# A change to a kernel

A Trainium2 kernel in raw Bass. Each change is traced through the code before it is run; then its result is given, and at the end why.

## The inputs

From the reference program:

~~~python
D_MODEL = 1024
BATCH = 1
SEQ = 256
DEPTH = 1
CHUNK = 64
HEAD_DIM = 64
N_RWKV_HEADS = 8
N_FOX_HEADS = 8
D_RWKV = N_RWKV_HEADS * HEAD_DIM
D_FOX = N_FOX_HEADS * HEAD_DIM
D_MIX = D_RWKV + D_FOX
DECAY_LORA = 64
AAA_LORA = 64
GATE_LORA = 128
R_OFF = 0
K_OFF = D_RWKV
V_OFF = 2 * D_RWKV
WD_OFF = 3 * D_RWKV
AD_OFF = WD_OFF + DECAY_LORA
GD_OFF = AD_OFF + AAA_LORA
RWKV_COLS = GD_OFF + GATE_LORA
FOX_COLS = 4 * D_FOX + N_FOX_HEADS
D_IN = RWKV_COLS + FOX_COLS
Q_BLOCK = 128
N_EXPERTS = 32
TOP_K = 4
D_EXPERT = D_MODEL
SWIGLU_ALPHA = 1.702
SWIGLU_LIMIT = 7.0
EXPERT_BLOCK = 256
NORM_EPS = 1e-6
GN_EPS = 64e-5
N_MOD = 6
kernel_name = 'hybrid_rwkv7_fox_moe_adaln_block'
_drawn_inputs = setup_inputs
def setup_inputs(seed: int = 0):
    key = jax.random.key(seed)
    ks = jax.random.split(key, 32)
    f32 = jnp.float32
    L = DEPTH
    nrm = lambda k, shape, s: jax.random.normal(k, shape, f32) * s
    gain = lambda k, shape: 1.0 + 0.05 * jax.random.normal(k, shape, f32)
    return {
        'x': nrm(ks[0], (BATCH, SEQ, D_MODEL), 1.0),
        'c': nrm(ks[1], (BATCH, D_MODEL), 1.0),
        'w_ada': nrm(ks[2], (L, D_MODEL, N_MOD * D_MODEL), D_MODEL ** -0.5),
        'b_ada': nrm(ks[3], (L, N_MOD * D_MODEL), 0.02),
        'norm1_g': gain(ks[4], (L, D_MODEL)),
        'w_in': nrm(ks[5], (L, D_MODEL, D_IN), D_MODEL ** -0.5),
        'mu_shift': jax.random.uniform(ks[6], (L, RWKV_COLS), f32),
        'w0': jax.random.uniform(ks[7], (L, D_RWKV), f32, -6.0, -1.0),
        'w2': nrm(ks[8], (L, DECAY_LORA, D_RWKV), 0.5 * DECAY_LORA ** -0.5),
        'a0': nrm(ks[9], (L, D_RWKV), 0.5),
        'a2': nrm(ks[10], (L, AAA_LORA, D_RWKV), AAA_LORA ** -0.5),
        'g2': nrm(ks[11], (L, GATE_LORA, D_RWKV), GATE_LORA ** -0.5),
        'k_k': 0.85 + nrm(ks[12], (L, D_RWKV), 0.05),
        'k_a': gain(ks[13], (L, D_RWKV)),
        'r_k': nrm(ks[14], (L, N_RWKV_HEADS, HEAD_DIM), 0.1),
        'gn_w': gain(ks[15], (L, D_RWKV)),
        'gn_b': nrm(ks[16], (L, D_RWKV), 0.02),
        'b_f': jax.random.uniform(ks[17], (L, N_FOX_HEADS), f32, 1.0, 5.0),
        'q_norm_g': gain(ks[18], (L, HEAD_DIM)),
        'k_norm_g': gain(ks[19], (L, HEAD_DIM)),
        'o_norm_g': gain(ks[20], (L, HEAD_DIM)),
        'w_out': nrm(ks[21], (L, D_MIX, D_MODEL), D_MIX ** -0.5),
        'norm2_g': gain(ks[22], (L, D_MODEL)),
        'w_router': nrm(ks[23], (L, D_MODEL, N_EXPERTS), D_MODEL ** -0.5),
        'b_router': nrm(ks[24], (L, N_EXPERTS), 0.01),
        'w_gate_up': nrm(ks[25], (L, N_EXPERTS, D_MODEL, 2 * D_EXPERT), D_MODEL ** -0.5),
        'b_gate_up': nrm(ks[26], (L, N_EXPERTS, 2 * D_EXPERT), 0.02),
        'w_down': nrm(ks[27], (L, N_EXPERTS, D_EXPERT, D_MODEL), D_EXPERT ** -0.5),
        'b_down': nrm(ks[28], (L, N_EXPERTS, D_MODEL), 0.02),
        'final_g': gain(ks[29], (D_MODEL,)),
    }
def setup_inputs(seed=0):
    import zlib
    import numpy as np
    out = dict(_drawn_inputs(seed))
    spreads = {}
    factors = {'gn_w': 2.972,
     'gn_b': 4.077,
     'q_norm_g': 4.365,
     'k_norm_g': 4.3,
     'b_router': 3.106,
     'b_gate_up': 6.822,
     'b_down': 8.0}
    for name, (base, spread) in spreads.items():
        noise = np.random.default_rng([zlib.crc32(name.encode()), seed]).standard_normal(out[name].shape)
        drawn = base * np.exp(spread * noise) if base else spread * noise
        out[name] = jnp.asarray(drawn.astype(out[name].dtype))
    for name, factor in factors.items():
        out[name] = (out[name] * factor).astype(out[name].dtype)
    return out
~~~

## The kernel

This version passes the check below. Parts that the changes do not touch are left out, as marked.

~~~python
import concourse.bass as bass
from concourse import mybir
from contextlib import ExitStack
F32 = mybir.dt.float32
F32R = mybir.dt.float32r
BF16 = mybir.dt.bfloat16
I32 = mybir.dt.int32
I8 = mybir.dt.int8
U32 = mybir.dt.uint32
ALU = mybir.AluOpType
ACT = mybir.ActivationFunctionType
AX = mybir.AxisListType
P = 128
D = 1024
KT = D // P
T = 256
TT = T // P
# ... lines 18 to 20 left out
NC = 512
# ... lines 22 to 24 left out
NE = 32
TOPK = 4
CT = 4
CAP = P // CT
# ... lines 29 to 31 left out
NI = NE + T * TOPK // CAP
# ... lines 33 to 44 left out
SUM_BANK = (4, 7, 0, 1)
# ... lines 46 to 62 left out
def build(nc, x, c, w_ada, b_ada, norm1_g, w_in, mu_shift, w0, w2, a0, a2, g2, k_k, k_a, r_k, gn_w,
# ... lines 64 to 66 left out
    with ctx:
        sems = {}
        def S(name):
            if name not in sems:
                sems[name] = ctx.enter_context(nc.semaphore(name))
            return sems[name]
# ... lines 73 to 84 left out
        both = Region((nc.sbuf_base + 63) // 64 * 64)
        raw = both("raw", [P, RING, KT, NC])
        ident = both("ident", [P, P])
        items = both("items", [1, NI + 3], I32)
        n_items = both("n_items", [1, 2], I32)
        last_item = both("last_item", [1, NE], I32)
        first_item = both("first_item", [1, NE + 1], I32)
        hback = place("hback", [P, P], F32, both.at)[0]
        pos = both("pos", [P, TT, NE])
        gates = both("gates", [P, TT, NE])
        slots = both("slots", [P, CAP])
# ... lines 96 to 114 left out
        onehot = moe("onehot", [P, TT, CAP])
        bias_i = moe("bias_i", [P, 4, 4])
        late = moe.at
        spare = moe("spare", [P, 1])
        ones = moe("ones", [P, P])
# ... lines 120 to 217 left out
        x1 = at_slot(4, "x1", [P, TT, D])
# ... lines 219 to 228 left out
        gT = at_slot(9, "gT", [P, T])
        rt = Region(base + 17 * SLOT)
        brt = rt("brt", [P, NE])
        logits = rt("logits", [P, TT, NE + TOPK])
        others = rt("others", [P, TT, NE + TOPK])
        top8 = rt("top8", [P, TT, 8])
        texp = rt("texp", [P, TT, NE])
        tsum = rt("tsum", [P, TT])
        shprod = rt("shprod", [P, KT, NE])
        sel = rt("sel", [P, TT, NE])
        nblk = rt("nblk", [P, NE])
        ends = rt("ends", [P, NE + 1])
# ... lines 241 to 245 left out
        isum = rt("isum", [P, 1])
# ... lines 247 to 259 left out
        bank = [ctx.enter_context(nc.psum_tensor(f"bank{i}", [P, NC], F32)) for i in range(8)]
# ... lines 261 to 272 left out
        def used(n):
# ... lines 274 to 276 left out
            return {'ada': (S("ada_used"), 2 * KT + 2 * j + 2), 'out': (S("wo_mm"), 3 + j)}[kind]
# ... lines 278 to 294 left out
        def gu_src(e, v):
            return gu_view[bass.ds(e, 1), :, v:v + 1, :].rearrange("e p v n -> (e p) (v n)")
        def gu_half(e, u):
            return gu_view[bass.ds(e, 1), :, u // 2:u // 2 + 1, u % 2 * 2 * D:(u % 2 + 1) * 2 * D].rearrange("e p v n -> (e p) (v n)")
        def dn_src(e, u, n=1):
            return dn_view[bass.ds(e, 1), :, u // 2:u // 2 + 1, u % 2 * 2 * D:(u % 2 + n) * 2 * D].rearrange("e p a n -> (e p) (a n)")
# ... lines 301 to 342 left out
        def _(sp):
            sp.dma_start(x_sb[:, :, :], x[0].rearrange("(t p) n -> p t n", p=P)).then_inc(S("x_in"), 16)
            for k in range(KT):
# ... lines 346 to 363 left out
            for k in range(KT):
# ... lines 365 to 372 left out
            for v in range(KT // 2):
# ... lines 374 to 378 left out
            sp.wait_ge(S("pr_ready"), NH)
            load_dn(sp, 1, 2, 1)
            for n, u in enumerate((0, 2)):
                sp.wait_ge(S("half_used"), n + 1)
                load_dn(sp, 0, u, 0)
            sp.wait_ge(S("mixf_ready"), 3)
            load_gu_half(sp, 1, 3, 1)
# ... lines 386 to 394 stand in the diff
                load_gu_half(sp, 1, u, 1)
            sp.wait_ge(S("items_ready"), 3)
            def next_gu(e, before, p):
                for v in range(KT // 2):
                    sp.wait_ge(*gu_done(before, 2 * v + 1))
                    load_gu(sp, e + 1, v, p)
            def next_dn(e, before, p):
# ... lines 402 to 405 left out
            before = sp.value_load(last_item[0:1, 0:1], min_val=0, max_val=NI)
            next_gu(1, before, 0)
            with sp.Fori(1, NE // 2 - 1) as q:
                for p in range(2):
                    e = 2 * q + p
                    before = sp.value_load(last_item[0:1, bass.ds(e - 2, 1)], min_val=0, max_val=NI)
                    next_dn(e, before, p)
                    before = sp.value_load(last_item[0:1, bass.ds(e - 1, 1)], min_val=0, max_val=NI)
                    next_gu(e, before, 1 - p)
            before = sp.value_load(last_item[0:1, NE - 4:NE - 3], min_val=0, max_val=NI)
            next_dn(NE - 2, before, 0)
            before = sp.value_load(last_item[0:1, NE - 3:NE - 2], min_val=0, max_val=NI)
            next_gu(NE - 2, before, 1)
            next_dn(NE - 1, before, 1)
            before = sp.value_load(last_item[0:1, NE - 2:NE - 1], min_val=0, max_val=NI)
# ... lines 421 to 428 left out
        def _(pool):
            made = [0]
            def step(ins):
                made[0] += 1
                ins.then_inc(S("pool_step"), 1)
                pool.wait_ge(S("pool_step"), made[0])
# ... lines 435 to 438 left out
            step(g.memset(ident[:, :], 0.0))
            keep(ident[:, :], [[-1, P]], 0, 1, ALU.not_equal, 1.0)
            step(g.memset(csw[:, :, :], 0.0))
            step(g.memset(selm[:, :], 0.0))
            g.memset(ones[:, :], 1.0).then_inc(S("consts"), 1)
# ... lines 444 to 451 left out
            for half in range(2):
                rows = slice(half * HD, half * HD + HD)
                step(g.tensor_copy(hsum[:, half:half + 1], blk[:, half * HD:half * HD + 1]))
                step(g.tensor_copy(identd[rows, :], ident[rows, rows]))
            step(g.memset(hsum[:, 2:CAP], 0.0))
            step(g.tensor_scalar(center[:, :], blk[:, :], -1.0 / HD, None, ALU.mult))
            g.tensor_tensor(center[:, :], center[:, :], ident[:, :], ALU.add).then_inc(S("consts"), 1)
# ... lines 459 to 471 left out
            g.iota(slots[:, :], pattern=[[1, CAP]], base=1, channel_multiplier=0,
                   allow_small_or_imprecise_dtypes=True).then_inc(S("consts"), 1)
            pool.wait_ge(S("ada_used"), KT + 6)
            g.memset(LR[:, :, :, :], 0.0).then_inc(S("LR_zero"), 1)
            pool.wait_ge(S("ada_used"), 2 * KT)
            for t in (Td, TdT):
                g.tensor_copy(t[:, :, :], identd[:, :].unsqueeze(1).to_broadcast([P, NU, BLK])).then_inc(S("T_ident"), 1)
# ... lines 479 to 483 left out
            for part in range(4):
                hs = slice(2 * part, 2 * part + 2)
                mask = causal[:, :].unsqueeze(1).to_broadcast([P, 2, P])
# ... lines 487 to 494 left out
            pool.dma_start(x1[:, :, :], x[0].rearrange("(t p) n -> p t n", p=P)).then_inc(S("late_in"), 16)
# ... lines 496 to 503 left out
            for q in range(CT):
                half = q // 2
                pool.dma_start(bdn[q * NE:(q + 1) * NE, :], b_down[0][:, half * NC:(half + 1) * NC]).then_inc(S("late2_in"), 16)
            for q in range(CT):
# ... lines 508 to 519 left out
            def weigh(i):
                e_i = pool.value_load(items[0:1, bass.ds(i + 1, 1)], min_val=0, max_val=NE - 1)
                pool.wait_ge(S("onehot_ready"), i + 1)
# ... lines 523 to 529 left out
            pool.wait_ge(S("items_ready"), 4)
            n_it = pool.value_load(n_items[0:1, 0:1], min_val=0, max_val=NI - NE) + NE
            pool.wait_ge(S("moe_free"), 1)
# ... lines 533 to 536 left out
        def _(act_e):
# ... lines 538 to 567 left out
            act_e.wait_ge(S("ada_used"), KT)
            a.activation(first4[:, :], bank[4][:, :], ACT.Copy).then_inc(S("quarters_ready"), 1)
# ... lines 570 to 613 left out
            a.activation(e_a[:, :, :], dtmp[:, :, :], ACT.Exp).then_inc(S("exps"), 1)
            a.activation(e_b[:, :, :], dtmp[:, :, :], ACT.Exp, scale=-1.0).then_inc(S("exps"), 1)
            take_tile(7)
            act_e.wait_ge(S("dist_ready"), 2)
            a.activation(e_c[:, :, :], dtmp[:, :, :], ACT.Exp).then_inc(S("exps"), 1)
            act_e.wait_ge(S("dist_ready"), 3)
            a.activation(cum[:, :, P:T], cum[:, :, P:T], ACT.Exp).then_inc(S("exps"), 1)
            a.activation(logd[:, :, 0:P], dtmp[:, :, 0:P], ACT.Exp).then_inc(S("exps"), 1)
            a.activation(logd[:, :, P:T], dtmp[:, :, P:T], ACT.Exp, scale=-1.0).then_inc(S("exps"), 1)
# ... lines 623 to 627 left out
            act_e.wait_ge(S("ada_used"), 2 * KT)
            a.activation(mid4[:, :], bank[4][:, :], ACT.Copy).then_inc(S("quarters_ready"), 1)
            act_e.wait_ge(S("tm_src"), 3)
            act_e.dma_start(brows[:, :], b_ada[0, 2 * D:].rearrange("(r n) -> r n", n=NC)).then_inc(S("lora_in"), 16)
            def take_tm(n):
# ... lines 633 to 636 left out
                a.activation(dst, src, ACT.Copy).then_inc(S("tm_ev"), 1)
# ... lines 638 to 646 left out
            for cc in range(TT):
                act_e.wait_ge(S("mv_mm"), cc + 1)
                dst = MVA[:, :, 0, :] if cc else MV0[:, :].rearrange("p (h v) -> p h v", h=NH)
                a.activation(dst, bank[2 + cc][:, :].rearrange("p (h v) -> p h v", h=NH), ACT.Copy).then_inc(S("mv_ev"), 1)
            take_tile(23)
            root(qkinv, 2 * T, 2)
            def take_x(s):
# ... lines 654 to 657 left out
                a.activation(XT_[rows, s % 2, :], bank[4][rows, :], ACT.Copy).then_inc(S("x_ev"), 1)
            take_x(0)
            for n in range(24, 31):
                take_tile(n)
                take_x(n - 23)
                if n == 26:
                    act_e.wait_ge(S("dist_ready"), 4)
                    a.activation(ncum[:, :], ncum[:, :], ACT.Exp).then_inc(S("exps"), 1)
# ... lines 666 to 670 left out
            def soften(h):
                act_e.wait_ge(S("smax"), h + 1)
                for t in range(TT):
                    cols = slice(0, P) if t == 0 else slice(P, 3 * P)
                    i = a.activation(pr[:, h % 2, cols], pr[:, h % 2, cols], ACT.Exp,
                                     bias=rmax[:, h % 2, t:t + 1], accum_out=rsum[:, h % 2, t:t + 1])
                i.then_inc(S("sexp"), 1)
            def take_prT(h):
# ... lines 679 to 681 left out
                a.activation(prT[:, h % 2, :], bank[5][:, 0:3 * P], ACT.Copy).then_inc(S("prT_ready"), 1)
# ... lines 683 to 688 left out
            act_e.wait_ge(S("ada_used"), 3 * KT)
            a.activation(last8[:, :], bank[3][:, :], ACT.Copy).then_inc(S("quarters_ready"), 1)
            take_prT(3)
            for n, (dst, b) in enumerate(((TMV0[:, :], 4), (TMA[:, 0:4, :, :].rearrange("p h a v -> p (h a v)"), 6),
                                          (TMA[:, 4:8, :, :].rearrange("p h a v -> p (h a v)"), 7))):
                act_e.wait_ge(S("tx_mm"), n + 1)
                a.activation(dst, bank[b][:, :], ACT.Copy).then_inc(S("tx_ev"), 1)
# ... lines 696 to 698 left out
            a.activation(Z1[:, :, :], bank[4][:, 0:T].rearrange("p (m v) -> p m v", m=NF), ACT.Copy)\
             .then_inc(S("z_ev"), 1)
            for t in range(2):
                act_e.wait_ge(S("y_mm"), 2 + t)
                a.activation(yT[:, 2 * t:2 * t + 2, :], bank[(7, 4)[t]][:, :].rearrange("p (m t) -> p m t", m=2),
                             ACT.Copy).then_inc(S("yT_ready"), 1)
# ... lines 705 to 712 left out
            a.activation(mrows[:, :], bank[0][0:NROWS, :], ACT.Copy).then_inc(S("mrows_ready"), 1)
# ... lines 714 to 723 left out
            def take_h2(t, n):
                act_e.wait_ge(S("h2_T"), 2 * t + n + 1)
                a.activation(h2T[:, 4 * n:4 * n + 4, t * P:(t + 1) * P],
                             bank[(0, 1, 6)[2 * t + n]][:, :].rearrange("p (k t) -> p k t", k=4), ACT.Copy)\
# ... lines 728 to 731 left out
            def square1(n):
                act_e.wait_ge(S("x1_ready"), n + 1)
                act_e.wait_ge(S("ss_ready"), TT + n)
                a.activation(x1q[:, :], x1[:, n // 2, n % 2 * NC:(n % 2 + 1) * NC], ACT.Square,
# ... lines 736 to 738 left out
            root2(0)
            def scale_rows(t):
                act_e.wait_ge(S("rms_ready"), 3 + 2 * t)
                act_e.wait_ge(S("h2_T"), 2 * t + 2)
                act_e.wait_ge(S("h2p_ready"), 2 * t + 2)
                a.activation(h2[t][:, :], h2[t][:, :], ACT.Copy, scale=rs2[:, t:t + 1]).then_inc(S("h2_ready"), 1)
            square1(2)
            take_h2(0, 0)
# ... lines 747 to 769 stand in the diff
                a.activation(evg[:, :], bank[5][:, :], ACT.Copy).then_inc(S("gu_ev"), 1)
            def take_xg(i):
                act_e.wait_ge(S("xg_mm"), i + 1)
                a.activation(xg[:, :], bank[3][:, 0:NQ], ACT.Copy).then_inc(S("xg_ready"), 1)
            def take_scat(i):
                act_e.wait_ge(S("st_mm"), i + 1)
                act_e.wait_ge(S("xT_ready"), i + 2)
                act_e.wait_ge(S("scattered"), i + 1)
                a.activation(scat[:, :], bank[3][:, T:2 * T], ACT.Copy).then_inc(S("scat_ready"), 1)
# ... lines 779 to 781 left out
            def item(i):
                take_gu(i)
                take_xg(i + 1)
                sigmoid(i)
                take_scat(i)
            def last_slab(e, after):
                act_e.wait_ge(S("dn_mm"), 4 * after)
# ... lines 789 to 794 stand in the diff
                i = a.activation(gate2q[rows, :], gate2[rows, j * NQ:(j + 1) * NQ], ACT.Copy, scale=1.0 / ALPHA)
            i.then_inc(S("gate2_ready"), 1)
            act_e.wait_ge(S("init_mm"), 1)
            act_e.wait_ge(S("items_ready"), 4)
            a.activation(sig[:, 0, 0, 0:1], ident[:, 0:1], ACT.Silu)
            with act_e.Fori(0, NE // 2 - 1) as q:
                after = act_e.value_load(first_item[0:1, bass.ds(2 * q, 1)], min_val=0, max_val=NI)
                for p in range(2):
                    first, e = after, 2 * q + p
                    after = act_e.value_load(first_item[0:1, bass.ds(e + 1, 1)], min_val=1, max_val=NI)
                    with act_e.Fori(first, after) as i:
                        item(i)
                    last_slab(e, after)
            after = act_e.value_load(first_item[0:1, NE - 2:NE - 1], min_val=1, max_val=NI)
            for p in range(2):
                first = after
                after = act_e.value_load(first_item[0:1, NE - 1 + p:NE + p], min_val=1, max_val=NI)
                with act_e.Fori(first, after) as i:
                    item(i)
                if p == 0:
                    last_slab(NE - 2, after)
            a.activation(spare[:, :], ident[:, 0:1], ACT.Sqrt)
            act_e.wait_ge(S("scattered"), after + 1)
            def square(n):
                t, cols = n // 2, slice(n % 2 * NC, (n % 2 + 1) * NC)
                a.activation(yq[:, cols], bank[SUM_BANK[n]][:, :], ACT.Square, accum_out=ss3[:, n:n + 1]).then_inc(S("ss_ready"), 1)
# ... lines 821 to 831 left out
        def _(dve):
            v = nc.vector
            made = [0]
            def step(ins):
                made[0] += 1
                ins.then_inc(S("dve_step"), 1)
                dve.wait_ge(S("dve_step"), made[0])
            def ts(out_, in_, s1, s2, op0, op1=None):
                return v.tensor_scalar(out_, in_, s1, s2, op0, op1) if op1 is not None \
                    else v.tensor_scalar(out_, in_, s1, None, op0)
            def stt(out_, in0, s, in1, op0, op1):
                return v.scalar_tensor_tensor(out=out_, in0=in0, scalar=s, in1=in1, op0=op0, op1=op1)
# ... lines 844 to 848 left out
            step(ts(colof('q_norm_g'), colof('q_norm_g'), HD ** -0.5, None, ALU.mult))
            dve.wait_ge(S("ss_ready"), TT)
            ts(ss[:, :], ss[:, :], 1.0 / D, NORM_EPS, ALU.mult, ALU.add).then_inc(S("ms_ready"), 1)
            dve.wait_ge(S("rms_ready"), 1)
            step(v.reciprocal(rs[:, :], rs[:, :]))
            for t in range(TT):
                ts(x_sb[:, t, :], x_sb[:, t, :], rs[:, t:t + 1], None, ALU.mult).then_inc(S("xn_ready"), 1)
# ... lines 856 to 858 left out
            v.tensor_reduce(sumsel[:, :], ident[:, :].rearrange("p (q c) -> p c q", q=CT)[:, 0:NROWS, :], AX.X,
                            ALU.add).then_inc(S("csw_ready"), 1)
            v.tensor_copy(selm[:, CT:2 * CT], ident[:, 0:P:CAP]).then_inc(S("csw_ready"), 1)
            dve.wait_ge(S("csw_ready"), 2)
            v.tensor_copy(hback[:, :].rearrange("p (h c) -> p h c", h=2),
                          sumsel[:, 0:2].unsqueeze(2).to_broadcast([P, 2, HD])).then_inc(S("hback_ready"), 1)
# ... lines 865 to 867 left out
            step(stt(modc[:, 8:16], modc[:, 8:16], 1.0, colof('norm1_g', 0, 8), ALU.add, ALU.mult))
            v.memset(ss[:, :], 0.0).then_inc(S("modc_ready"), 1)
            for k in range(4, KT):
                dve.wait_ge(S("xnT"), k // 2 + 1)
                ts(hT[:, k, :], bank[k // 2][:, (k % 2) * T:(k % 2) * T + T], modc[:, 8 + k:9 + k], modc[:, k:k + 1], ALU.mult, ALU.add)\
                    .then_inc(S("hT_rest"), 1)
            def shift(n, j):
# ... lines 875 to 877 left out
                step(tt(dtmp[:, 0:k, :], pz[:, 4 * j:4 * j + k, 0:T], pz[:, 4 * j:4 * j + k, 1:T + 1],
                        ALU.subtract))
                dst = (r_f, k_f, v_f, lora)[j]
                for t, m in enumerate(tiles):
                    i = stt(dst[:, t, :], dtmp[:, t, :], colof('mu_shift', m), pz[:, m, 1:T + 1],
# ... lines 883 to 885 left out
            def inverse(t, cols, k):
                dve.wait_ge(S("hrms"), k)
                step(v.reciprocal(t[:, 0:cols], t[:, 0:cols]))
                v.memset(spare[:, :], 0.0).then_inc(S("inv_ready"), 1)
# ... lines 890 to 894 left out
            step(ts(logd[:, :, :], logd[:, :, :], -EXPM05, None, ALU.mult))
            for m in range(NF):
                for cc in range(TT):
                    i = v.tensor_tensor_scan(cum[:, m, cc * P:(cc + 1) * P],
                                             ones[:, 0:P], logd[:, m, cc * P:(cc + 1) * P], 0.0,
# ... lines 900 to 903 left out
            tt(d1c, cumc, cumc[:, :, HD - 1:HD].to_broadcast([P, NF * TT, P]), ALU.subtract)\
# ... lines 905 to 907 left out
            tt(dtmp[:, :, :], dtmp[:, :, :], logd[:, :, :], ALU.subtract).then_inc(S("dist_ready"), 1)
            dve.wait_ge(S("exps"), 3)
            step(tt(dtmp[:, :, 0:P], cum[:, :, P:T], logd[:, :, P:T], ALU.subtract))
            tt(dtmp[:, :, P:T], cum[:, :, 0:P], cum[:, :, P - 1:P].to_broadcast([P, NF, P]), ALU.subtract)\
                .then_inc(S("dist_ready"), 1)
            dve.wait_ge(S("exps"), 6)
            dve.wait_ge(S("ada_used"), KT + 2)
            shift(1, 1)
            for m in range(NF):
                i = ts(kk_f[:, m, :], k_f[:, m, :], colof('k_k', m), None, ALU.mult)
# ... lines 918 to 920 left out
            for m in range(NF):
                i = ts(dtmp[:, m, :], a_f[:, m, :], -1.0, colof('k_a', m), ALU.add, ALU.mult)
# ... lines 923 to 925 left out
            ts(kinv[:, :], bank[2][:, 0:T], 1e-24, None, ALU.max).then_inc(S("hms"), 1)
# ... lines 927 to 955 left out
            def take_lr(us):
                for u in us:
                    dve.wait_ge(S("lr_mm"), u + 1)
                    b = bank[4 + u % 4][:, :].rearrange("p (a b t) -> p a (b t)", a=2, b=2)
                    v.copy_predicated(LR[:, u, :, :].rearrange("p (a b) t -> p a (b t)", a=2),
                                      lrmask[:, :, :].rearrange("p b t -> p (b t)").unsqueeze(1)
                                      .to_broadcast([P, 2, 2 * P]), b).then_inc(S("lr_ev"), 1)
# ... lines 963 to 982 left out
            ts(qkinv[:, :], bank[5][:, :], 1.0 / HD, NORM_EPS, ALU.mult, ALU.add).then_inc(S("hms"), 1)
# ... lines 984 to 1013 left out
            v.tensor_tensor_scan(ncum[:, :], ones[0:NH, 0:1].to_broadcast([NH, T]), fz[:, :], 0.0,
                                 ALU.mult, ALU.subtract).then_inc(S("ncum_ready"), 1)
            for s in range(4, 7):
                update(s)
            for m in range(NF):
                i = stt(bonus[:, m, :], bonus[:, m, :], colof('gn_b', m), g_f[:, m, :], ALU.add, ALU.mult)
            step(i)
            def weigh(h):
# ... lines 1022 to 1032 left out
                ts(rmax[:, h % 2, :], rmax[:, h % 2, :], -1.0, None, ALU.mult).then_inc(S("smax"), 1)
            def normalize(h):
# ... lines 1035 to 1037 left out
                ts(p_h[:, 0:P], p_h[:, 0:P], rinv[:, h % 2, 0:1], None, ALU.mult)
                ts(p_h[:, P:3 * P], p_h[:, P:3 * P], rinv[:, h % 2, 1:2], None, ALU.mult)\
# ... lines 1040 to 1055 left out
            step(ts(pf[:, 12:16, :], pf[:, 12:16, :], colof('o_norm_g'), None, ALU.mult))
# ... lines 1057 to 1064 left out
            for m in range(NF):
                dve.wait_ge(S("ysq_ready"), m // 2 + 1)
                i = stt(yT[:, m, :], bank[(7, 4)[m // 2]][:, (m % 2) * T:(m % 2) * T + T], colof('gn_w', m), g_f[:, m, :],
# ... lines 1068 to 1071 left out
            ts(yinv[:, :], bank[6][:, 0:T], 1.0 / HD, GN_EPS, ALU.mult, ALU.add).then_inc(S("hms"), 1)
# ... lines 1073 to 1086 left out
            ts(oinv[:, :], bank[0][:, 0:T], 1.0 / HD, NORM_EPS, ALU.mult, ALU.add).then_inc(S("hms"), 1)
# ... lines 1088 to 1094 left out
            stt(scale2[:, :], scale2[:, :], 1.0, n2g[:, :], ALU.add, ALU.mult).then_inc(S("scale_ready"), 1)
            dve.wait_ge(S("scale_ready"), 1)
            def add_mix(n):
# ... lines 1098 to 1101 left out
                tt(x1[:, t, cols], xtmp[:, :], x1[:, t, cols], ALU.add).then_inc(S("x1_ready"), 1)
                dve.wait_ge(S("x1_ready"), n + 1)
                tt(h2[t][:, cols], x1[:, t, cols], scale2[:, cols], ALU.mult).then_inc(S("h2p_ready"), 1)
                if n < 2:
                    dve.wait_ge(S("opened"), 2)
                    v.tensor_copy(bank[SUM_BANK[n]][:, :], x1[:, t, cols]).then_inc(S("x1_moved"), 1)
            for t in range(TT):
                v.memset(logits[:, t, NE:], NONE)
            v.memset(ends[:, 0:1], 0.0)
            add_mix(0)
            dve.wait_ge(S("shift_in"), 16 * 3)
            step(tt(shprod[:, :, :], shprod[:, :, :], shcol[:, :].unsqueeze(2).to_broadcast([P, KT, NE]), ALU.mult))
# ... lines 1114 to 1117 left out
            step(ts(ss2[:, 0:1], ss2[:, 0:1], 1.0 / D, NORM_EPS, ALU.mult, ALU.add))
            stt(ss2[:, 0:1], ss2[:, 1:2], 1.0 / D, ss2[:, 0:1], ALU.mult, ALU.add).then_inc(S("ms_ready"), 1)
# ... lines 1120 to 1128 left out
            v.tensor_copy(h2T[:, 4:KT, P:T], bank[2][:, :].rearrange("p (k t) -> p k t", k=4)).then_inc(S("h2T_last"), 1)
            v.memset(scat[:, :], 0.0).then_inc(S("scat_ready"), 1)
            dve.wait_ge(S("shw_mm"), 1)
            v.tensor_copy(shT[:, :, :], bank[5][:, 3 * NE:3 * NE + KT].rearrange("p (b q) -> p b q", b=2))
            tt(shw[:, :], bank[5][:, 2 * NE:3 * NE], brt[:, :], ALU.add)
            dve.wait_ge(S("ss_ready"), TT + 4)
            step(ts(ss2[:, 2:3], ss2[:, 2:3], 1.0 / D, NORM_EPS, ALU.mult, ALU.add))
            stt(ss2[:, 2:3], ss2[:, 3:4], 1.0 / D, ss2[:, 2:3], ALU.mult, ALU.add).then_inc(S("ms_ready"), 1)
            dve.wait_ge(S("rms_ready"), 4)
            v.reciprocal(rs2[:, 1:2], rs2[:, 1:2]).then_inc(S("rms_ready"), 1)
            dve.wait_ge(S("rms_ready"), 5)
            dve.wait_ge(S("router_mm"), 1)
            for t in range(TT):
                i = stt(logits[:, t, 0:NE], bank[3][:, t * NE:(t + 1) * NE], rs2[:, t:t + 1], shw[:, :], ALU.mult, ALU.add)
            step(i)
# ... lines 1144 to 1189 stand in the diff
            dve.wait_ge(S("items_ready"), 4)
            dve.wait_ge(S("biasT_ready"), 1)
            dve.wait_ge(S("gate2_ready"), 1)
            K = KSTEPS
            class Body:
                def __init__(self, i):
                    self.i, self.at = i, {}
                def step(self, name, ins):
                    self.at[name] = len(self.at) + 1
                    ins.then_inc(S("item_step"), 1)
                def wait(self, name):
                    dve.wait_ge(S("item_step"), self.i * K + self.at[name])
            def select(i):
                e_i = dve.value_load(items[0:1, bass.ds(i + 1, 1)], min_val=0, max_val=NE - 1)
                for t in range(TT):
                    ins = ts(onehot[:, t, :], slots[:, :], pos[:, t, bass.ds(e_i, 1)], None, ALU.is_equal)
                ins.then_inc(S("onehot_ready"), 1)
            def pick_tokens(i, body):
                body.step("slots", ts(slots[:, :], slots[:, :], float(CAP), None, ALU.add))
                body.wait("slots")
# ... lines 1210 to 1212 left out
            def pick_bias(i, body):
                e = dve.value_load(items[0:1, bass.ds(i + 1, 1)], min_val=0, max_val=NE - 1)
                body.step("bias", v.tensor_copy(bias_i[:, :, :].rearrange("p b j -> p (b j)"),
                                                biasT[:, bass.ds(e, 1), :, :].rearrange("p e b j -> p (e b j)")))
            turned = bank[2][:, :].rearrange("p (b j c) -> p b j c", b=4, j=4)
            def join(i, body):
                dve.wait_ge(S("turned"), i + 2)
                body.wait("bias")
                body.step("gate", tt(gated[:, :, :, :], turned[:, :, 0:2, :],
                                     bias_i[:, :, 0:2].unsqueeze(3).to_broadcast([P, 4, 2, CAP]), ALU.add))
                body.wait("gate")
                ts(gated[:, :, :, :], gated[:, :, :, :], LIMIT, None, ALU.min).then_inc(S("gate_ready"), 1)
                tt(ups[:, :, :, :], turned[:, :, 2:4, :],
                   bias_i[:, :, 2:4].unsqueeze(3).to_broadcast([P, 4, 2, CAP]), ALU.add).then_inc(S("tr_ev"), 1)
            def act(i, body):
                dve.wait_ge(S("tr_ev"), i + 2)
                body.step("clip", ts(ups[:, :, :, :], ups[:, :, :, :], 1.0 - LIMIT, 1.0 + LIMIT, ALU.max, ALU.min))
# ... lines 1230 to 1238 left out
            def item(i):
# ... lines 1240 to 1246 left out
                take_xT(i + 1)
                assert len(body.at) == K
            n_it = dve.value_load(n_items[0:1, 0:1], min_val=0, max_val=NI - NE) + NE
            item(0)
            with dve.Fori(1, n_it) as i:
# ... lines 1252 to 1255 left out
            def mean(t):
                dve.wait_ge(S("ss_ready"), TT + 4 + 2 * t + 2)
                step(ts(ss3[:, 2 * t:2 * t + 1], ss3[:, 2 * t:2 * t + 1], 1.0 / D, NORM_EPS, ALU.mult, ALU.add))
                stt(ss3[:, 2 * t:2 * t + 1], ss3[:, 2 * t + 1:2 * t + 2], 1.0 / D, ss3[:, 2 * t:2 * t + 1], ALU.mult, ALU.add)\
# ... lines 1260 to 1263 left out
            def finish(n):
                t, cols = n // 2, slice(n % 2 * NC, (n % 2 + 1) * NC)
                dve.wait_ge(S("ss_ready"), TT + 5 + n)
                stt(yo[:, t, cols], bank[SUM_BANK[n]][:, :], rs3[:, t:t + 1], fg[:, cols], ALU.mult, ALU.mult)\
# ... lines 1268 to 1277 left out
        def _(pe):
# ... lines 1279 to 1281 left out
            tr(bank[5][:, 0:NROW], rowv[:, :], ident[0:NROW, 0:NROW]).then_inc(S("rowsT"), 1)
            def ada_rows(k, rows, b):
                for q in range(CT):
                    i = mm(bank[b][q * CAP:(q + 1) * CAP, :], csw[:, k, :], rows[:, q * NC:(q + 1) * NC],
                           start=k == 0, stop=k == KT - 1)
                i.then_inc(S("ada_used"), 1)
            def turn_x(pair):
                for k in (2 * pair, 2 * pair + 1):
                    for t in range(TT):
                        pe.wait_ge(S("xn_ready"), t + 1)
                        i = tr(bank[k // 2][:, (k % 2) * T + t * P:(k % 2) * T + (t + 1) * P],
                               x_sb[:, t, k * P:(k + 1) * P], ident[:, :])
# ... lines 1294 to 1301 left out
            for s in range(4):
                i = mm(bank[6][:, 4 * s:4 * s + 4], first4[:, s * P:(s + 1) * P], ident[:, 0:P:CAP], start=True, stop=True)
            i.then_inc(S("col_mm"), 1)
            def project(n):
# ... lines 1306 to 1311 left out
                for n_k, k in enumerate((0, 1, 4, 5, 2, 3, 6, 7)):
# ... lines 1313 to 1316 left out
                    i = mm(bank[n % 2][0:w, 0:T], raw[:, slot_of(where_m), k, (m % 4) * P:(m % 4) * P + w], hT[:, k, :],
                           start=(n_k == 0), stop=(n_k == KT - 1))
# ... lines 1319 to 1508 left out
            def turn_probs(h):
# ... lines 1510 to 1512 left out
                for b in range(3):
                    i = tr(bank[5][:, b * P:(b + 1) * P], pr[:, h % 2, b * P:(b + 1) * P], ident[:, :])
# ... lines 1515 to 1596 left out
            mm(bank[0][0:NROWS, :], selm[:, CT:3 * CT], mid4[:, :], start=True, stop=False)
            mm(bank[0][0:NROWS, :], selm[:, 0:2 * CT], last8[:, :], start=False, stop=False)
            mm(bank[0][0:NROWS, :], ident[0:NROWS, 0:NROWS], brows[:, :], start=False, stop=True).then_inc(S("mod_mm"), 1)
# ... lines 1600 to 1613 left out
            def open_sums(ns):
                for n in ns:
                    mm(bank[SUM_BANK[n]][:, :], zero[:, 0:P], zero[:, :], start=True, stop=False).then_inc(S("opened"), 1)
            pe.wait_ge(S("consts"), 4)
            open_sums((0, 1))
# ... lines 1619 to 1626 left out
            mix_out(2, 0).then_inc(S("half_used"), 1)
            pe.wait_ge(S("inv_ready"), 4)
            back_heads(oinv, 0, (1, 0), 17)
            mix_out(3, 0).then_inc(S("half_used"), 1)
            pe.wait_ge(S("mixf_ready"), 3)
            def turn_h2(t, n):
                pe.wait_ge(S("h2p_ready"), 2 * t + n + 1)
                for k in range(4):
# ... lines 1635 to 1642 stand in the diff
                        pe.wait_ge(S("h2T_ready"), 2 + t)
                    i = mm(bank[3][:, t * NE:(t + 1) * NE], h2T[:, k, t * P:(t + 1) * P], wr[:, k, :],
                           start=(k == 0), stop=(k == KT - 1))
                return i
            for n in range(4):
                mix_out(n, 1).then_inc(S("wo_mm"), 1)
            turn_h2(0, 0)
            turn_h2(0, 1)
            pe.wait_ge(S("shw_ready"), 1)
            pe.wait_ge(S("shift_in"), 16 * 3)
            for b in range(2):
                tr(bank[5][:, 3 * NE + b * CT:3 * NE + (b + 1) * CT], shrow[:, b:2 * P:2], ident[0:CT, 0:CT])
            mm(bank[5][:, 2 * NE:3 * NE], ones[:, :], shw[:, :], start=True, stop=True).then_inc(S("shw_mm"), 1)
# ... lines 1656 to 1683 stand in the diff
                    pe.wait_ge(S("xT_ready"), i)
                    pe.wait_ge(S("scat_ready"), i)
                for t in range(TT):
                    for j in range(CT):
                        g = mm(bank[3][j * CAP:(j + 1) * CAP, 0:NQ], onehot[:, t, :],
                               h2[t][:, j * NQ:(j + 1) * NQ], start=t == 0, stop=t == TT - 1)
                g.then_inc(S("xg_mm"), 1)
            def turn_tokens(i):
                pe.wait_ge(S("xg_ready"), i + 1)
                for b in range(NQ // P):
                    g = tr(bank[3][:, b * P:(b + 1) * P], xg[:, b:NQ:2], ident[:, :])
                g.then_inc(S("xT_mm"), 1)
            def turn_gates(i):
                pe.wait_ge(S("gatehot_ready"), i + 1)
                pe.wait_ge(S("xg_ready"), i + 2)
                for t in range(TT):
                    g = tr(bank[3][:, T + t * P:T + (t + 1) * P],
                           gatehot[:, t, :, :].rearrange("p j c -> p (j c)"), ident[:, :])
                g.then_inc(S("st_mm"), 1)
            def gate_up(i, u, p, q):
                if u % 2 == 0:
                    pe.wait_ge(*gu_landed(u // 2, p, q))
                if u == 0:
                    pe.wait_ge(S("xT_ready"), i + 1)
                    pe.wait_ge(S("gu_ev"), i + 1)
                for j in range(CT):
                    g = mm(bank[5][j * CAP:(j + 1) * CAP, :], xT[:, u % 2, u // 2, :],
                           gu_slab(u, p)[:, j * NC:(j + 1) * NC], start=u == 0, stop=u == KT - 1)
                g.then_inc(S("gu_mm"), 1)
            def down(i, p, q):
                pe.wait_ge(S("aT_ready"), i + 1)
                pe.wait_ge(S("y_ev"), i + 1)
                for u in range(4):
                    if u != 1:
                        pe.wait_ge(*dn_landed(u, p, q))
                    for k in (2 * u, 2 * u + 1):
                        for j in range(CT):
                            at = (k % 2) * D + j * NQ
                            g = mm(bank[6][j * CAP:(j + 1) * CAP, 0:NQ], aT[:, k % 4, k // 4, :],
                                   dn_slab(u, p)[:, at:at + NQ], start=k == 0, stop=k == KT - 1)
                    g.then_inc(S("dn_mm"), 1)
            def turn(i):
                pe.wait_ge(S("gu_ev"), i + 2)
                pe.wait_ge(S("tr_ev"), i + 1)
                for b in range(4):
                    g = tr(bank[2][:, b * P:(b + 1) * P], evg[:, pairs(b)], ident[:, :])
                g.then_inc(S("turned"), 1)
            def scatter(i):
                pe.wait_ge(S("y_ev"), i + 2)
                pe.wait_ge(S("scat_ready"), i + 2)
                scatter_part(0, False).then_inc(S("half_scattered"), 1)
            def scatter_rest(i, last_=False):
                pe.wait_ge(S("half_scattered"), i + 2)
                scatter_part(1, last_).then_inc(S("scattered"), 1)
            def scatter_part(part, last_):
                for j in range(CT):
                    t = (j + part) % TT
                    rows = slice(j * CAP, (j + 1) * CAP)
                    o = bank[SUM_BANK[2 * t + j // 2]][:, (j % 2) * NQ:(j % 2 + 1) * NQ]
                    g = mm(o, scat[rows, t * P:(t + 1) * P], evy[rows, :], start=False, stop=last_)
                return g
# ... lines 1745 to 1753 stand in the diff
            for t in range(TT):
                for half in range(NOUT):
                    q, r = 2 * t + half, 2 * half + t
# ... lines 1757 to 1779 stand in the diff
NROWDMA = 17
def kernel(**inputs):
    import numpy as np
    import concourse.bacc as bacc
    from concourse.bass_utils import run_bass_kernel_spmd
    nc = bacc.Bacc("TRN2", target_bir_lowering=False, num_devices=1)
    arrays, args = {}, []
    for name in _INS:
# ... lines 1788 to 1797 left out
~~~

## The check

Each version is built for the chip and then run in the instruction-level simulator with its race detector on. The run must end, and the outputs must be finite and agree with the reference within bounds. A version can fail by a data race, a semaphore race, a deadlock, NaN or inf, wrong values, a read of memory that it has not written, or a refusal by the build. The simulator fills memory that was never written with NaN and refuses most reads of bytes that still belong to an earlier tile.

## Change 1, to the kernel above

~~~diff
--- before.py
+++ after.py
@@ -386,9 +386,9 @@
             for j, u in enumerate((1, 3)):
                 sp.wait_ge(*used(NS - 2 + j))
                 load_dn(sp, 0, u, 0)
-            free = {6: (S("x1_moved"), 4), 7: (S("h2p_ready"), 4), 4: (S("router_mm"), 1), 5: (S("bias_T"), 1),
+            free = {6: (S("x1_moved"), 4), 7: (S("h2p_ready"), 4), 4: (S("router_mm"), 1), 5: (S("opened"), 4),
                     2: (S("init_mm"), 1)}
-            for u in (7, 6, 4, 5, 2):
+            for u in (7, 4, 5, 6, 2):
                 if u == 2:
                     sp.wait_ge(S("gate2_ready"), 1)
                 sp.wait_ge(*free[u])
@@ -747,23 +747,22 @@
             take_h2(0, 1)
             take_h2(1, 0)
             square1(3)
+            scale_rows(0)
             act_e.wait_ge(S("ms_ready"), 3)
             a.activation(rs2[:, 1:2], ss2[:, 2:3], ACT.Sqrt).then_inc(S("rms_ready"), 1)
-            act_e.wait_ge(S("opened"), 4)
-            for n in (2, 3):
-                a.activation(bank[SUM_BANK[n]][:, :], x1[:, 1, (n - 2) * NC:(n - 1) * NC], ACT.Copy).then_inc(S("x1_moved"), 1)
+            a.activation(spare[:, :], ident[:, 0:1], ACT.Exp)
+            scale_rows(1)
             act_e.wait_ge(S("tdiff"), 1)
             a.activation(texp[:, :, :], texp[:, :, :], ACT.Exp).then_inc(S("texp_ready"), 1)
-            scale_rows(0)
-            scale_rows(1)
             act_e.wait_ge(S("bias_T"), 1)
             bT = bank[6][:, :].rearrange("p (b j e) -> p e b j", j=4, e=NE)
             for half in range(2):
                 pair = slice(2 * half, 2 * half + 2)
                 i = a.activation(biasT[:, :, :, pair], bT[:, :, :, pair], ACT.Identity, bias=float(half))
             i.then_inc(S("biasT_ready"), 1)
-            act_e.wait_ge(S("gT_mm"), 1)
-            a.activation(gT[:, :], bank[6][:, 0:T], ACT.Copy).then_inc(S("gT_ready"), 1)
+            act_e.wait_ge(S("opened"), 4)
+            for n in (2, 3):
+                a.activation(bank[SUM_BANK[n]][:, :], x1[:, 1, (n - 2) * NC:(n - 1) * NC], ACT.Copy).then_inc(S("x1_moved"), 1)
             def take_gu(i):
                 act_e.wait_ge(S("gu_mm"), 8 * i + 8)
                 act_e.wait_ge(S("turned"), i + 1)
@@ -789,6 +788,8 @@
                 load_dn(act_e, e + 1, 3, 0)
             act_e.wait_ge(S("moe_free"), 1)
             take_xg(0)
+            act_e.wait_ge(S("gT_mm"), 1)
+            a.activation(gT[:, :], bank[6][:, 0:T], ACT.Copy).then_inc(S("gT_ready"), 1)
             act_e.wait_ge(S("late2_in"), 16 * 11)
             for j in range(CT):
                 rows = slice(j * CAP, (j + 1) * CAP)
@@ -1144,46 +1145,47 @@
             for t in range(TT):
                 i = v.max(top8[:, t, :], logits[:, t, 0:NE])
             step(i)
-            tt(texp[:, :, :], logits[:, :, 0:NE], top8[:, :, 0:1].to_broadcast([P, TT, NE]), ALU.subtract)\
-                .then_inc(S("tdiff"), 1)
             step(v.memset(top8[:, :, TOPK:], NONE))
             for t in range(TT):
                 i = v.match_replace(others[:, t, :], in_to_replace=top8[:, t, :], in_values=logits[:, t, :], imm_value=TAKEN)
             step(i)
             tt(sel[:, :, :], others[:, :, 0:NE], logits[:, :, 0:NE], ALU.not_equal).then_inc(S("sel_ready"), 1)
+            tt(texp[:, :, :], logits[:, :, 0:NE], top8[:, :, 0:1].to_broadcast([P, TT, NE]), ALU.subtract)\
+                .then_inc(S("tdiff"), 1)
+            v.memset(bias_i[:, :, :], 0.0).then_inc(S("moe_free"), 1)
+            ranks = bank[2][:, 0:TT * NE].rearrange("p (t e) -> p t e", t=TT)
             dve.wait_ge(S("sel_ready"), 1)
+            dve.wait_ge(S("rank_mm"), 1)
+            step(stt(pos[:, :, 0:1], ranks[:, :, 0:1], 1.0, sel[:, :, 0:1], ALU.add, ALU.mult))
+            for t in range(TT):
+                i = ts(onehot[:, t, :], slots[:, :], pos[:, t, 0:1], None, ALU.is_equal)
+            i.then_inc(S("onehot_ready"), 1)
             dve.wait_ge(S("texp_ready"), 1)
             step(tt(texp[:, :, :], texp[:, :, :], sel[:, :, :], ALU.mult))
             step(v.tensor_reduce(tsum[:, :], texp[:, :, :], AX.X, ALU.add))
             step(v.reciprocal(tsum[:, :], tsum[:, :]))
             tt(gates[:, :, :], texp[:, :, :], tsum[:, :].unsqueeze(2).to_broadcast([P, TT, NE]), ALU.mult)\
                 .then_inc(S("sel_ready"), 1)
-            v.memset(bias_i[:, :, :], 0.0).then_inc(S("moe_free"), 1)
-            dve.wait_ge(S("rank_mm"), 1)
+            dve.wait_ge(S("rank_mm"), 2)
             step(ts(nblk[:, :], bank[5][:, 2 * NE:3 * NE], 1.0, 15.25, ALU.max, ALU.add))
             step(ts(nblk[:, :], nblk[:, :], 1.0 / CAP, ROUND, ALU.mult, ALU.add))
             step(ts(nblk[:, :], nblk[:, :], -ROUND, None, ALU.add))
             step(v.tensor_tensor_scan(ends[:, 1:NE + 1], ones[:, 0:NE], nblk[:, :], 0.0, ALU.mult, ALU.add))
-            dve.wait_ge(S("rank_mm"), 2)
-            step(stt(pos[:, :, :], ends[:, 0:NE].unsqueeze(1).to_broadcast([P, TT, NE]), float(CAP),
-                     bank[2][:, 0:TT * NE].rearrange("p (t e) -> p t e", t=TT), ALU.mult, ALU.add))
-            step(stt(pos[:, :, :], pos[:, :, :], 1.0, sel[:, :, :], ALU.add, ALU.mult))
-            for t in range(TT):
-                i = ts(onehot[:, t, :], slots[:, :], pos[:, t, 0:1], None, ALU.is_equal)
-            i.then_inc(S("onehot_ready"), 1)
+            v.tensor_copy(first_item[:, :], ends[0:1, :]).then_inc(S("items_ready"), 1)
+            ts(n_items[:, :], ends[0:1, NE:NE + 1].to_broadcast([1, 2]), float(-NE), None, ALU.add).then_inc(S("items_ready"), 1)
+            ts(last_item[:, :], ends[0:1, 1:NE + 1], -1.0, None, ALU.add).then_inc(S("items_ready"), 1)
             def take_xT(i):
                 dve.wait_ge(S("xT_mm"), i + 1)
                 tt(xT[:, :, :, :].rearrange("p b q c -> p (b q) c"),
                    bank[3][:, 0:T].rearrange("p (b q c) -> p (b q) c", b=2, q=CT),
                    shT[:, :, :].rearrange("p b q -> p (b q)").unsqueeze(2).to_broadcast([P, 2 * CT, CAP]), ALU.add)\
                     .then_inc(S("xT_ready"), 1)
+            take_xT(0)
             step(ts(icmp[:, :], ends[:, 1:NE + 1], iota_p[:, 0:1], None, ALU.is_le))
             step(v.tensor_reduce(isum[:, :], icmp[:, :], AX.X, ALU.add))
             ts(isum[:, :], isum[:, :], float(NE - 1), None, ALU.min).then_inc(S("sel_ready"), 1)
-            v.tensor_copy(first_item[:, :], ends[0:1, :]).then_inc(S("items_ready"), 1)
-            ts(n_items[:, :], ends[0:1, NE:NE + 1].to_broadcast([1, 2]), float(-NE), None, ALU.add).then_inc(S("items_ready"), 1)
-            ts(last_item[:, :], ends[0:1, 1:NE + 1], -1.0, None, ALU.add).then_inc(S("items_ready"), 1)
-            take_xT(0)
+            step(stt(pos[:, :, :], ends[:, 0:NE].unsqueeze(1).to_broadcast([P, TT, NE]), float(CAP), ranks, ALU.mult, ALU.add))
+            step(stt(pos[:, :, :], pos[:, :, :], 1.0, sel[:, :, :], ALU.add, ALU.mult))
             dve.wait_ge(S("rank_mm"), 3)
             v.tensor_copy(items[:, :], bank[2][0:1, 3 * P:3 * P + NI + 3]).then_inc(S("items_ready"), 1)
             v.memset(evy[:, :], 0.0).then_inc(S("turned"), 1)
@@ -1635,8 +1637,8 @@
                     i = tr(bank[(0, 1, 6, 2)[2 * t + n]][:, k * P:(k + 1) * P],
                            h2[t][:, (4 * n + k) * P:(4 * n + k + 1) * P], ident[:, :])
                 i.then_inc(S("h2_T"), 1)
-            def route(t):
-                for k in range(KT):
+            def route(t, ks):
+                for k in ks:
                     if (t, k) == (1, 4):
                         pe.wait_ge(S("h2T_last"), 1)
                     elif k % 4 == 0:
@@ -1656,28 +1658,22 @@
             turn_h2(1, 0)
             pe.wait_ge(S("late2_in"), 16 * 11)
             pe.wait_ge(S("x1_ready"), 4)
-            route(0)
+            route(0, range(4))
             turn_h2(1, 1)
-            open_sums((2, 3))
-            route(1).then_inc(S("router_mm"), 1)
+            route(0, range(4, KT))
+            route(1, range(KT)).then_inc(S("router_mm"), 1)
             for b in range(4):
                 i = tr(bank[6][:, b * P:(b + 1) * P], bgu[:, pairs(b)], ident[:, :])
             i.then_inc(S("bias_T"), 1)
+            open_sums((2, 3))
             pe.wait_ge(S("sel_ready"), 1)
             pe.wait_ge(S("consts"), 5)
-            mm(bank[5][:, 2 * NE:3 * NE], ones[:, :], sel[:, 0, :], start=True, stop=False)
-            mm(bank[5][:, 2 * NE:3 * NE], ones[:, :], sel[:, 1, :], start=False, stop=True).then_inc(S("rank_mm"), 1)
             mm(bank[2][:, 0:NE], stri[:, :], sel[:, 0, :], start=True, stop=True)
             mm(bank[2][:, NE:2 * NE], ones[:, :], sel[:, 0, :], start=True, stop=False)
             mm(bank[2][:, NE:2 * NE], stri[:, :], sel[:, 1, :], start=False, stop=True)\
                 .then_inc(S("rank_mm"), 1)
-            pe.wait_ge(S("sel_ready"), 2)
-            pe.wait_ge(S("biasT_ready"), 1)
-            for t in range(TT):
-                for q in range(CT):
-                    i = mm(bank[6][q * NE:(q + 1) * NE, t * P:(t + 1) * P], gates[:, t, :], ident[:, :],
-                           start=True, stop=True)
-            i.then_inc(S("gT_mm"), 1)
+            mm(bank[5][:, 2 * NE:3 * NE], ones[:, :], sel[:, 0, :], start=True, stop=False)
+            mm(bank[5][:, 2 * NE:3 * NE], ones[:, :], sel[:, 1, :], start=False, stop=True).then_inc(S("rank_mm"), 1)
             def gather(i):
                 pe.wait_ge(S("onehot_ready"), i + 1)
                 if not isinstance(i, int):
@@ -1745,9 +1741,16 @@
             pe.wait_ge(S("moe_free"), 1)
             pe.wait_ge(S("h2_ready"), TT)
             gather(0)
-            pe.wait_ge(S("sel_ready"), 3)
-            mm(bank[2][0:1, 3 * P:4 * P], isum[:, 0:1], ident[:, :], start=True, stop=True).then_inc(S("rank_mm"), 1)
+            pe.wait_ge(S("sel_ready"), 2)
+            pe.wait_ge(S("biasT_ready"), 1)
+            for t in range(TT):
+                for q in range(CT):
+                    i = mm(bank[6][q * NE:(q + 1) * NE, t * P:(t + 1) * P], gates[:, t, :], ident[:, :],
+                           start=True, stop=True)
+            i.then_inc(S("gT_mm"), 1)
             turn_tokens(0)
+            pe.wait_ge(S("items_ready"), 1)
+            after0 = pe.value_load(first_item[0:1, 1:2], min_val=1, max_val=NI)
             pe.wait_ge(S("gT_ready"), 1)
             pe.wait_ge(S("tiles_ready"), 6)
             pe.wait_ge(S("x1_moved"), 4)
@@ -1757,23 +1760,29 @@
                     rows = slice(r * NE, (r + 1) * NE)
                     mm(bank[SUM_BANK[q]][:, :], gT[rows, t * P:(t + 1) * P], bdn[rows, :],
                        start=False, stop=False).then_inc(S(("gu_ev", "y_ev", "tr_ev", "init_mm")[q]), 1)
-            pe.wait_ge(S("items_ready"), 3)
-            pe.wait_ge(S("biasT_ready"), 1)
-            with pe.Fori(0, NE // 2) as q:
+            pe.wait_ge(S("sel_ready"), 3)
+            mm(bank[2][0:1, 3 * P:4 * P], isum[:, 0:1], ident[:, :], start=True, stop=True).then_inc(S("rank_mm"), 1)
+            def expert(first, after, p, q):
+                with pe.Fori(first, after) as i:
+                    for u in range(KT):
+                        gate_up(i, u, p, q)
+                    gather(i + 1)
+                    turn(i)
+                    scatter(i - 1)
+                    turn_gates(i)
+                    turn_tokens(i + 1)
+                    scatter_rest(i - 1)
+                    down(i, p, q)
+            expert(0, after0, 0, 0)
+            after1 = pe.value_load(first_item[0:1, 2:3], min_val=1, max_val=NI)
+            expert(after0, after1, 1, 0)
+            with pe.Fori(1, NE // 2) as q:
                 after = pe.value_load(first_item[0:1, bass.ds(2 * q, 1)], min_val=0, max_val=NI)
                 for p in range(2):
-                    e, first = 2 * q + p, after
-                    after = pe.value_load(first_item[0:1, bass.ds(e + 1, 1)], min_val=0, max_val=NI)
-                    with pe.Fori(first, after) as i:
-                        for u in range(KT):
-                            gate_up(i, u, p, q)
-                        gather(i + 1)
-                        turn(i)
-                        scatter(i - 1)
-                        turn_gates(i)
-                        turn_tokens(i + 1)
-                        scatter_rest(i - 1)
-                        down(i, p, q)
+                    first = after
+                    after = pe.value_load(first_item[0:1, bass.ds(2 * q + p + 1, 1)], min_val=0, max_val=NI)
+                    expert(first, after, p, q)
+            pe.wait_ge(S("items_ready"), 4)
             n_it = pe.value_load(n_items[0:1, 0:1], min_val=0, max_val=NI - NE) + NE
             scatter(n_it - 1)
             scatter_rest(n_it - 1, True)
~~~

### Trace

**Step 1. Hunks in diff order.**
- Sync queue: load order becomes 7, 4, 5, 6, 2; slot 5 is released by `opened` 4 instead of `bias_T` 1.
- ACT, first hunk: `scale_rows` moves ahead of the softmax Exp, a dummy Exp into `spare` is added, and the bank 0/1 copies of x1 move after `biasT`.
- ACT, second hunk: the `gT` copy out of bank 6 follows `take_xg(0)`.
- DVE: `tdiff` and `moe_free` move. An early `pos[:, :, 0:1]` is formed from `ranks` (bank 2). `rank_mm` 1 and 2 swap meaning. The three `items_ready` producers move up, `take_xT(0)` moves before `icmp`, and the full `pos` is computed after `isum`.
- PE: `route` is split; `open_sums((2, 3))` follows `bias_T`; rank matmuls are reordered; `gT_mm` follows `gather(0)`; the `isum` matmul into bank 2 moves after the init sums; experts 0 and 1 are peeled.

**Step 2. Sync loads.** Does `opened` 4 cover the readers of slot 5 that `bias_T` covered? On PE, `bias_T` precedes `open_sums((2, 3))`, and the tensor engine page states that matmuls start and complete in program order. `opened` 4 is thus later than `bias_T`. Slot 6 waits for `x1_moved` 4, which ACT raises after `opened` 4 and `biasT`; neither needs slot 6. The body of `load_gu_half` is left out.

**Step 3. ACT reorder.** Can `scale_rows(0)` block something it needs? It waits for `rms_ready` 3, `h2_T` 2 and `h2p_ready` 2. `h2_T` 2 comes from `turn_h2(0, 1)`, ahead of both `route` parts. `scale_rows(1)` needs `rms_ready` 5 (DVE's `v.reciprocal(rs2[:, 1:2]`, fed by ACT's own earlier Sqrt) and `h2_T` 4 from `turn_h2(1, 1)`, which needs only `h2p_ready` 4 beyond `route(0, range(4))`. No cycle appears. The dummy Exp writes `spare`; DVE's memsets of it in `inverse` precede the `ms_ready` 3 that ACT has just waited for, so that write is ordered.

**Step 4. Split router accumulation.** `route(0, range(4))` opens bank 3 with `start` at k=0. `turn_h2(1, 1)` then writes bank 2, and `route(0, range(4, KT))` continues bank 3. A first-matmul flag clears only its own bank, so the partial sum survives. `route(1)` starts after group 0 has ended. Good.

**Step 5. Banks 0, 1 and 6.** `open_sums((2, 3))` writes banks 0 and 1, previously read by `take_h2(0, 0)` and `take_h2(0, 1)`. PE runs it after the complete `route(0)`, which consumes both halves of `h2T`, behind the `h2T_ready` waits (the `.then_inc` in `take_h2` is unprinted). For bank 6, `gT_mm` waits for `biasT_ready`, and `gT_ready` is awaited before any `down`. These close.

**Step 6. Semaphore counts.** `rank_mm`: 1 is the bank 2 ranks, 2 is the bank 5 counts, 3 is the items row, all on PE in order. DVE uses 1 for `ranks`, 2 for `nblk`, 3 for `items`. `sel_ready`: 1 is `sel`, 2 is `gates`, 3 is `isum`, all from DVE; PE waits for 1, 2, 3 in that order. `items_ready` 1 is `first_item`, which is what `after0` reads; `n_items` is read after 4. The counts agree.

**Step 7. Early `onehot`.** For expert 0, `ends[:, 0:1]` is 0, so (rank + 1) × sel equals the full formula's column. `slots` is ordered because PE waited for `consts` 5 before `rank_mm`. The value is right.

**Step 8. Earlier `moe_free`.** ACT may now write `xg` while DVE still uses `texp` and `tsum`. Whether `xg` overlays them depends on left-out placement lines, so nothing is concluded here.

**Step 9. Bank 2 between DVE and PE.** `ranks` is not a copy: `ranks = bank[2][:, 0:TT * NE].rearrange(...)`. It is read twice. The first read is `stt(pos[:, :, 0:1], ranks[:, :, 0:1], ...)` after `rank_mm` 1. The second now sits after the `isum` increment:

`ts(isum[:, :], ...).then_inc(S("sel_ready"), 1)` raises `sel_ready` to 3, then `step(stt(pos[:, :, :], ends..., float(CAP), ranks, ALU.mult, ALU.add))` reads bank 2, partitions 0 to 127, columns 0 to 63.

On PE: `pe.wait_ge(S("sel_ready"), 3)`, then `mm(bank[2][0:1, 3 * P:4 * P], isum[:, 0:1], ident[:, :], start=True, stop=True)`, a write to bank 2, partition 0, columns 384 to 511.

Is there another edge from the second `ranks` read to that matmul? The read increments only `dve_step`, which PE does not wait for on any printed line. PE's preceding waits are `items_ready` 1 (raised before `take_xT(0)`), `gT_ready` and `x1_moved` (last raised by ACT from earlier work) and `tiles_ready` 6. The printed lines do not show who raises `tiles_ready`, but DVE's visible code goes straight from the `isum` increment to the read, so no DVE increment between that read and `rank_mm` 3 can feed PE. In the other direction DVE waits for `rank_mm` 3 only after the read. The two accesses are unordered.

**Step 10. Does it count when the columns differ?** The Trainium skill's PSUM page says that a TensorE write and a VectorE access in the same bank and 32-partition quadrant collide even at disjoint columns, and that the hardware neither arbitrates nor stalls. Both accesses touch quadrant 0 of bank 2. In the old text the `ranks` read was a completed `step` before `isum` was even computed, so `sel_ready` 3 covered it; the move removed that cover.

**Step 11. Does timing hide it?** PE first runs four 512-column init sums, so the matmul may often arrive after the short DVE read. Nothing enforces that: with `gT_ready`, `tiles_ready` or `x1_moved` early, or DVE late at `take_xT(0)`, PE sits at `sel_ready` 3 and fires exactly as the read starts. A detector that judges by ordering edges reports it on any schedule; one that needs overlap in time might not.

**Step 12. Remaining places.** `turn(0)` overwrites bank 2 after `gu_ev` 2. ACT raises that after `turned` 1, which follows DVE's `items` copy, so it is ordered. Peeled `expert(0, after0, 0, 0)` and `expert(after0, after1, 1, 0)` reproduce q=0 with p=0, 1, and the loop resumes at `first_item[2]`. `take_xT(0)` waits for `xT_mm`, which needs nothing from `icmp` or `items`. No deadlock is visible.

**Step 13. Weighing.** The single fault found is the unordered bank 2 pair: DVE's second read of `ranks` against PE's items-row matmul, released by an increment issued before that read. Values would probably come out right, since the bytes differ. The forecast is a data race in the form of a PSUM bank conflict; the remaining doubt is whether the detector needs actual overlap.

Verdict before the run: it fails with a data race (chance of passing: 14 in 100).

### Result

The version failed with a data race.

~~~text
PsumBankConflict: PSUM bank conflict (core 0): PE WRITE(bank2) and the earlier DVE READ(bank2) both use PSUM bank 2, partitions 0-31, and nothing orders them: the earlier instruction is DVE instruction #286 and engine PE is only synchronized with DVE instructions through #285.
Prior Instruction I-1905 : DVE TensorScalarPtr out=[dt.float32@pos_56_set:[[64, 128], [1, 64]]] in=[dt.float32@ends_188_set:[[33, 128], [0, 2], [1, 32]], 32, dt.float32@bank2_set:[[512, 128], [1, 64]]] op0=AluOpType.mult reverse0=False op1=AluOpType.add reverse1=False apply_transpose=False is_tensor_scalar_addr=False is_scalar_tensor_tensor=True is_tensor_tensor_scan=False negate_second_output=False  update:S[dve_step]++1
Current Instruction I-3697 :  PE Matmult wait:S[sel_ready]>=3 out=[dt.float32@bank2_set+384:[[512, 1], [1, 128]]] in=[dt.float32@ident_50_set:[[128, 128], [1, 128]], dt.float32@isum_194_set:[[1, 128], [1, 1]]] start_tensor_calc=True stop_tensor_calc=True tile_size=(128, 32) tile_position=(0, 0)  update:S[rank_mm]++1
~~~

## Trying a fix

Step 9 found this fault. DVE instruction #286, I-1905, is the full `pos` read of `ranks`; PE's I-3697 waits only for `sel_ready` 3, which covers DVE through #285. That read must complete before the `isum` increment, whose wait on PE then orders both.

~~~diff
--- before.py
+++ after.py
@@ -1184,6 +1184,6 @@
             step(ts(icmp[:, :], ends[:, 1:NE + 1], iota_p[:, 0:1], None, ALU.is_le))
             step(v.tensor_reduce(isum[:, :], icmp[:, :], AX.X, ALU.add))
+            step(stt(pos[:, :, :], ends[:, 0:NE].unsqueeze(1).to_broadcast([P, TT, NE]), float(CAP), ranks, ALU.mult, ALU.add))
             ts(isum[:, :], isum[:, :], float(NE - 1), None, ALU.min).then_inc(S("sel_ready"), 1)
-            step(stt(pos[:, :, :], ends[:, 0:NE].unsqueeze(1).to_broadcast([P, TT, NE]), float(CAP), ranks, ALU.mult, ALU.add))
             step(stt(pos[:, :, :], pos[:, :, :], 1.0, sel[:, :, :], ALU.add, ALU.mult))
             dve.wait_ge(S("rank_mm"), 3)
~~~

The `step` around the `ranks` read waits for its completion before `isum` raises `sel_ready` to 3, so PE's bank 2 write is ordered behind it. The early `onehot`, the early `items_ready` increments and the peeled experts stay. No count changes, and the read needs only `ends` and ranks already awaited, so no new cycle arises. The remaining risk is a second fault later in the run, in the expert loops or in overlaid tiles whose placement is left out. Chance of passing: 83 in 100.

The patched version passed the check.

The run confirms that with the read completed ahead of the `isum` increment no fault is left in the simulator; the patched version was not run on a chip. It cures the fault. One step of the overlap goes: `sel_ready` 3 now comes after the full `ranks` read, while the multiply by `sel` stays behind it. "must complete before the `isum` increment" is too strong: an increment on the read itself, awaited by PE, would order the pair too.

## Why change 1 failed

The Trainium skill's PSUM page gives the rule: a TensorE write and a VectorE access to one bank and 32-partition quadrant must not overlap, and the hardware does not arbitrate. Before the change, the read was a completed `step` ahead of `icmp`, so the `isum` increment covered it. On a chip an actual overlap raises `PSUM_COLLISION` and can corrupt the values read; whether the timing overlaps there is not run.

The trace in hindsight. Step 9 decided it, and step 10 gave the bank and quadrant rule. Step 13's remark that the values would probably come out right "since the bytes differ" does not hold for an actual overlap on a chip, where the same page has colliding readers get wrong data at disjoint columns too. The result settles the doubt of steps 11 and 13: the check reported the pair for lack of an ordering edge. The pass of the patched version supports the closures of steps 2 to 7 and 12 in the simulator, since it keeps those changes. It also shows no fault from the earlier `moe_free` that step 8 left open, though the placement lines stay unseen. Steps 2 and 5 rested partly on unprinted lines, and step 9 left the producer of `tiles_ready` unseen.

To carry over. When a ScalarE or VectorE access to a PSUM bank is moved, check that TensorE's next write to that bank and quadrant still waits for an increment raised once the access has completed, even if the columns differ.
